# A change to a kernel

A Trainium2 kernel in raw Bass. Each change is traced through the code before it is run; then its result is given, and at the end why.

## The inputs

From the reference program:

~~~python
D_MODEL = 1024
BATCH = 1
SEQ = 256
DEPTH = 2
HEAD_DIM = 64
Q_BLOCK = 128
ROPE_THETA = 10000.0
NORM_EPS = 1e-6
A_HEADS = 8
A_KV_HEADS = 2
IDX_HEADS = 4
IDX_DIM = 64
DSA_TOPK = 256
B_HEADS = 8
B_KV_HEADS = 2
SWA_WINDOW = 128
C_HEADS = 8
C_KV_HEADS = 2
CMP_STRIDE = 16
CMP_LEN = 2 * CMP_STRIDE
CMP_HIDDEN = 128
SLC_BLOCK = 64
SLC_TOPN = 16
NSA_WINDOW = 512
D_HEADS = 8
Q_LORA = 256
KV_LORA = 128
NOPE_DIM = 64
ROPE_DIM = 32
V_DIM = 64
N_EVEN = (DEPTH + 1) // 2
N_ODD = DEPTH // 2
AB_SPLITS = (A_HEADS * HEAD_DIM, A_KV_HEADS * HEAD_DIM, A_KV_HEADS * HEAD_DIM, IDX_HEADS * IDX_DIM, IDX_DIM, IDX_HEADS, A_HEADS * HEAD_DIM, B_HEADS * HEAD_DIM, B_KV_HEADS * HEAD_DIM, B_KV_HEADS * HEAD_DIM, B_HEADS * HEAD_DIM)
AB_COLS = sum(AB_SPLITS)
AB_WIDTH = (A_HEADS + B_HEADS) * HEAD_DIM
CD_SPLITS = (C_HEADS * HEAD_DIM,) + (C_KV_HEADS * HEAD_DIM,) * 6 + (C_HEADS * 3, C_HEADS * HEAD_DIM, Q_LORA, KV_LORA, ROPE_DIM, D_HEADS * V_DIM)
DEPTH_2 = 1
N_MOD = 6
def setup_inputs(seed=0):
    out = dict(first_inputs(seed))
    for name, value in second_inputs(seed + 1).items():
        if name != "x":
            out[name + "_2"] = value
    return out
def setup_inputs(seed=0):
    import zlib
    import numpy as np
    out = dict(_drawn_inputs(seed))
    spreads = {}
    factors = {'a_qk_norm': 8.0,
     'a_kidx_norm': 3.982,
     'b_qk_norm': 8.0,
     'b_sinks': 64.0,
     'cd_norm': 4.69,
     'c_q_norm': 8.0,
     'c_k_norm': 8.0,
     'c_cmp_pe': 4.367,
     'd_q_lat_norm': 8.0,
     'd_kv_lat_norm': 7.853,
     'd_nope_norm': 8.0,
     'd_rope_norm': 8.0,
     'norm1_g_2': 40.739,
     'lambda_q1_2': 8.0,
     'lambda_k1_2': 8.0,
     'lambda_q2_2': 3.318,
     'lambda_k2_2': 8.0,
     'subln_g_2': 200.0,
     'pool_scale_2': 4.389,
     'norm2_g_2': 24.718,
     'b_router_group_2': 44.443,
     'b_router_expert_2': 48.363,
     'final_g_2': 25.505}
    for name, (base, spread) in spreads.items():
        noise = np.random.default_rng([zlib.crc32(name.encode()), seed]).standard_normal(out[name].shape)
        drawn = base * np.exp(spread * noise) if base else spread * noise
        out[name] = jnp.asarray(drawn.astype(out[name].dtype))
    for name, factor in factors.items():
        out[name] = (out[name] * factor).astype(out[name].dtype)
    return out
~~~

## The kernel

This version passes the check below. Parts that the changes do not touch are left out, as marked.

~~~python
import math
from contextlib import ExitStack
import numpy as np
import concourse.bass as bass
from concourse import mybir
P = 128
D = 1024
SEQ = 256
NT = SEQ // P
KD = D // P
HD = 64
NEG = -1.0e30
REMOVED = -3.0e38
EPS = 1e-6
TOPK_ROUNDS = min(256, SEQ // 4) // 8
N_CMP = SEQ // 16 - 1
NE = 32
FC = 4
CAP = 64
SLOTS = 6
SLOT = 4096
# ... lines 22 to 27 left out
CD_ORDER = [*((f"qc{h}", 64 * h, 64) for h in PAIRS), ("ks", 768, 128), ("kw", 1024, 128), ("kr", 2200, 32),
# ... lines 29 to 31 left out
            ("zc", 1304, 512), ("zd", 2232, 512), ("gc", 1280, 24)]
def columns(order):
    at, out = 0, {}
    for name, _, n in order:
        out[name] = at
        at += n
    return out, at
AB, AB_N = columns(AB_ORDER)
CD, CD_N = columns(CD_ORDER)
CONST_SIZES = [("ident", P), ("cos64", NT * 64), ("sin64", NT * 64), ("cos32", NT * 32), ("sin32", NT * 32),
               ("ccos", 64), ("csin", 64), ("cosE", NT * 16), ("sinE", NT * 16), ("causal", P), ("band", P),
               ("cmpmask", NT * 16), ("rank", 8), ("before", P), ("iota", CAP)]
SMALL_SIZES = [("ab_col", KD), ("cd_col", KD), ("qlat_col", 2), ("kvlat_col", 1), ("gain_ab", 5 * 64),
               ("gain_cd", 3 * 64), ("gain_kc", 64), ("gain_kr", 32), ("gain_dq", 96), ("gain_dk", 64),
               ("sinks", 8), ("pe", 32), ("subln", 128), ("pool_scale", 512), ("b_router", 36), ("lambdas", 256),
               ("c_col", KD)]
def offsets(sizes):
    at, out = 0, {}
    for name, n in sizes:
        out[name] = (at, n)
        at += n
# ... lines 53 to 59 stand in the diff
ALL_UNITS = [u for part in UNITS for u in part]
U0 = [0, 8, 16, 20, 24]
def build(nc, x, ab_w, ab_out_w, cd_w, cmp_w1, cmp_w2, uq_w, ukv_w, cd_out_w, ada_w, ada_b, in_w, pool_mt, pool_w,
          router_w, out_w, norm_rows, gate_w, up_w, down_w, consts, smalls, out):
    F32, BF16, U8 = mybir.dt.float32, mybir.dt.bfloat16, mybir.dt.uint8
    ALU, ACT, AX = mybir.AluOpType, mybir.ActivationFunctionType, mybir.AxisListType
    ctx = ExitStack()
    with ctx:
        def sb(name, shape, dt=F32):
            return ctx.enter_context(nc.sbuf_tensor(name, shape, dt))
# ... lines 70 to 84 left out
        def upto(name, n):
            return sem(name), before_stage.get(name, 0) + n
        def sem(name):
            name = stage_of.get(name, name)
            if name not in made:
                made[name] = ctx.enter_context(nc.semaphore("s_" + name))
            return made[name]
        ring = [sb(f"ring{i}", [P, SLOT]) for i in range(SLOTS)]
        X = sb("X", [P, NT, D])
        hT = sb("hT", [P, KD, SEQ])
        Y = sb("Y", [P, NT, AB_N])
        MOD = sb("MOD", [P, 6, D])
        QT = sb("QT", [P, 16, SEQ])
        PB = sb("PB", [P, 2, 1024])
        PTB = sb("PTB", [P, 2, 2, 512])
# ... lines 100 to 104 left out
        dmask = sb("dmask", [P, NT, SEQ], BF16)
        st = sb("st", [P, 64])
        st2 = sb("st2", [P, 64])
        rs = sb("rs", [P, 64])
# ... lines 109 to 113 left out
        sk = sb("sk", [P, 24 * 4])
        top8 = sb("top8", [P, 8])
        tmp = sb("tmp", [P, 512])
# ... lines 117 to 123 stand in the diff
        share = sb("share", [P, P])
        RW = sb("RW", [P, KD, 36])
        cs = sb("cs", [P, 2, KD])
        WT = sb("WT", [P, NT, NE])
        bank = [ctx.enter_context(nc.psum_tensor(f"bank{i}", [P, 512], F32)) for i in range(8)]
# ... lines 129 to 132 left out
        def const(name, rows=P):
            a, n = CO[name]
            return C[0:rows, a:a + n]
        def small(name, rows=P):
            a, n = SM[name]
            return SMB[0:rows, a:a + n]
        ident = const("ident")
        scrA = PB[:, :, :].rearrange("p a n -> p (a n)")
        scrB = PTB[:, :, :, :].rearrange("p a b n -> p (a b n)")
        Dq = hT[:, :, :].rearrange("p k n -> p (k n)")[:, 0:1536].rearrange("p (t n) -> p t n", t=NT)
        mod_flat = MOD[:, :, :].rearrange("p a n -> p (a n)")
        Dk = mod_flat[:, 3584:5120].rearrange("p (t n) -> p t n", t=NT)
# ... lines 145 to 150 left out
        def part(a, n, k=1):
# ... lines 152 to 161 left out
        chunks = []
        def rows(w, k):
            return w.rearrange("(p k) n -> p k n", k=k)
        def add_cols(tag, w, total, k=KD):
            for c in range(-(-total // 512)):
                n = min(512, total - 512 * c)
                chunks.append((f"{tag}{c}", [(0, k * n, k, rows(w, k)[:, :, 512 * c:512 * c + n])],
                               (f"{tag}_mm", 2 * c + 2)))
        def add_ada(lo, hi):
            for c in range(lo, hi):
                chunks.append((f"ada{c}", [(0, SLOT, KD, rows(ada_w, KD)[:, :, 512 * c:512 * c + 512])],
                               ("ada_mm", c + 1)))
        add_cols("abin", ab_w, AB_N)
# ... lines 175 to 183 stand in the diff
        add_ada(7, 11)
        chunks.append(("pool", [(0, 2048, 8, pool_mt), (2048, 512, 4, pool_w), (2560, D, 1, norm_rows[:, 1:2])],
                       ("G_rows", 2)))
        add_ada(11, 12)
        add_cols("wout", out_w, D)
        index = {c[0]: i for i, c in enumerate(chunks)}
        NFRONT = len(chunks)
        E0 = NFRONT % SLOTS
        loads_of = [0] * SLOTS
        level = []
        for i, c in enumerate(chunks):
            loads_of[i % SLOTS] += 16 * len(c[1])
# ... lines 196 to 201 stand in the diff
        def eslot(j):
            return (E0 + j) % SLOTS
        def ada_during(u):
            return [u] if u < 7 else {U0[3]: [7], U0[3] + 1: [8], U0[3] + 2: [9], U0[3] + 3: [10, 11]}.get(u, [])
        block = ctx.enter_context(nc.Block())
        def score_of(u, h):
            kind, g, t = ALL_UNITS[u]
            K = SEQ if (t or kind == "E") else P
            b = 2 * (u % 2)
            if K == P:
# ... lines 212 to 214 left out
        def _(sp):
            sp.dma_start(X[:, :, :], x.rearrange("(t p) n -> p t n", p=P)).then_inc(sem("ld_x"), 16)
            for i, (name, parts, _) in enumerate(chunks):
# ... lines 218 to 223 left out
                for off, n, k, src in parts:
                    dst = ring[i % SLOTS][:, off:off + n].rearrange("p (k n) -> p k n", k=k)
                    sp.dma_start(dst, src).then_inc(sem(f"slot{i % SLOTS}"), 16)
# ... lines 227 to 229 left out
                if name == "win3":
                    sp.wait_ge(*upto("pv", U0[3]))
# ... lines 232 to 259 left out
            sp.dma_start(out.rearrange("(t p) n -> p t n", p=P), X[:, :, :]).then_inc(sem("st"), 16)
            sp.wait_ge(*upto("st", 16))
# ... lines 262 to 266 left out
        def _(pool):
            pool.memset(mhalf[:, :], -0.5).then_inc(sem("half"), 1)
            pool.wait_ge(*upto("half", 1))
            for n, (name, a, k) in enumerate(ROOTS):
                r = N_CMP if name == "kc" else P
                pool.wait_ge(*upto("ms", n + 1))
                pool.tensor_tensor(rs[0:r, a:a + k], st2[0:r, a:a + k], mhalf[0:r, a:a + k], ALU.pow)\
                    .then_inc(sem("root"), 1)
        @block.scalar
        def _(act):
            def sumsq(src, dst, name, scratch):
                act.activation(scratch, src, ACT.Square, accum_out=dst).then_inc(sem(name), 1)
# ... lines 279 to 303 left out
            def exp_unit(u):
                kind, g, t = ALL_UNITS[u]
                K = SEQ if (t or kind == "E") else P
# ... lines 307 to 309 left out
                scale = 96 ** -0.5 if kind == "D" else 0.125
# ... lines 311 to 314 left out
                if kind == "B":
                    act.activation(sk[:, 4 * u:4 * u + 4], sk[:, 4 * u:4 * u + 4], ACT.Exp).then_inc(sem("sinkexp"), 1)
            def evac_PT(u):
# ... lines 318 to 322 left out
                act.activation(PTB[:, u % 2, 1, :], bank[5][:, :], ACT.Copy).then_inc(sem("ptA"), 1)
            def attention(part, ada=lambda u: ()):
                lo, hi = U0[part], U0[part + 1]
                exp_unit(lo)
                exp_unit(lo + 1)
                for u in range(lo, hi):
                    evac_PT(u)
                    for c in ada(u):
                        act.wait_ge(*upto("ada_mm", c + 1))
                        act.activation(ada_p, bank[7][:, :], ACT.Copy).then_inc(sem("ada_p"), 1)
                    if u + 2 < hi:
                        exp_unit(u + 2)
# ... lines 335 to 337 left out
            act.activation(cs[:, 1, :], small("c_col"), ACT.Silu).then_inc(sem("c_e"), 1)
            evac_T("abx", KD, lambda j: hT[:, j, :], lambda j: SEQ, lambda j: SMB[:, j:j + 1])
            for c in evac_cols("abin", AB_N, 4):
                if c in (2, 4):
# ... lines 342 to 345 left out
                    act.activation(scrA[:, 0:1344], Y[:, t, 0:1344], ACT.Square).then_inc(sem("ab_sq"), 1)
            for t in range(NT):
                act.wait_ge(*upto("abin_Pa" if t == 0 else "abin_Pv", 6))
                z = Y[:, t, AB["za"]:AB["za"] + 1024]
                act.activation(z, z, ACT.Silu).then_inc(sem("ab_z"), 1)
# ... lines 351 to 355 left out
            attention(0, ada_during)
            evac_T("abm", KD, lambda j: hT[:, j, :], lambda j: SEQ)
            act.wait_ge(*upto("about_x", 4))
            norm_rows_of_x("cd")
            evac_T("cdx", KD, lambda j: hT[:, j, :], lambda j: SEQ,
                   lambda j: SMB[:, SM["cd_col"][0] + j:SM["cd_col"][0] + j + 1])
            for c in evac_cols("cdin", CD_N, 3):
                if c in (2, 4):
                    t = c // 4
                    if t == 1:
# ... lines 366 to 378 stand in the diff
                act.activation(Dk[:, 0, :].rearrange("p (h d) -> p h d", h=8)[:, 4 * half:4 * half + 4, 0:64],
                               b3[:, :, 0:64], ACT.Copy).then_inc(sem("d_a"), 1)
                act.activation(Dv[:, 0, 256 * half:256 * half + 256].rearrange("p (h d) -> p h d", h=4),
                               b3[:, :, 64:128], ACT.Copy).then_inc(sem("d_a"), 1)
            act.wait_ge(*upto("kc_raw", 1))
            act.activation(kcv[0:N_CMP, 2, :], kcv[0:N_CMP, 0, :], ACT.Square).then_inc(sem("kc_sq"), 1)
            act.wait_ge(*upto("uq_mm", 2))
            act.activation(Dq[:, 0, 0:512], bank[0][:, :], ACT.Copy).then_inc(sem("d_a"), 1)
# ... lines 387 to 404 stand in the diff
            for t in range(NT):
                act.wait_ge(*upto("c_shift", t + 1))
                if t == 1:
                    act.wait_ge(*upto("c_pv", 1))
                act.activation(scrA[:, 128 * t:128 * t + 128], scrA[:, 128 * t:128 * t + 128], ACT.Exp, scale=0.125)\
                   .then_inc(sem("c_exp"), 1)
                for half in range(2):
# ... lines 412 to 417 stand in the diff
                act.wait_ge(*upto("dq_T", j + 1))
                act.activation(QT[0:96, 2 * j:2 * j + 2, :], bank[4 + j % 4][0:96, :], ACT.Copy)\
                   .then_inc(sem("dq_Ta"), 1)
            attention(2)
            evac_T("cdm", KD, lambda j: hT[:, j, :], lambda j: SEQ)
# ... lines 423 to 426 left out
            evac_T("e1x", KD, lambda j: hT[:, j, :], lambda j: SEQ)
            for c in evac_cols("win", 2048):
                pass
            for j in range(0, 4, 2):
                act.wait_ge(*upto("eq_T", j + 1))
                act.activation(QT[:, 2 * j:2 * j + 2, :], bank[4 + j % 4][:, :], ACT.Copy).then_inc(sem("eq_Ta"), 1)
            attention(3, ada_during)
            act.wait_ge(*upto("post", U0[4]))
            for t in range(NT):
                act.activation(scrA[:, 512 * t:512 * t + 512], Y[:, t, 0:512], ACT.Square).then_inc(sem("esub_sq"), 1)
# ... lines 437 to 445 left out
            def silu_gates(e, first=False):
                for c in range(FC):
# ... lines 448 to 450 left out
                    act.activation(sig[:, c, :], bank[c][:, 0:SEQ], ACT.Silu).then_inc(sem("hid_e"), 1)
# ... lines 452 to 457 left out
            def gathered_silu(e, first=False):
# ... lines 459 to 461 left out
                act.activation(SIG, bank[1][:, 0:256], ACT.Silu).then_inc(sem("g_sig"), 1)
            def take_hidden(e, first=False):
# ... lines 464 to 466 left out
                act.activation(HG, bank[3][:, 0:256], ACT.Copy).then_inc(sem("g_hc"), 1)
# ... lines 468 to 496 left out
        def _(v):
            count = {}
            def go(ins, name):
                ins.then_inc(sem(name), 1)
                count[name] = count.get(name, 0) + 1
            def link(ins, name="dve"):
# ... lines 503 to 512 stand in the diff
                    if col is None:
                        go(v.tensor_copy(dst(j), bank[4 + j % 4][:, 0:cols(j)]), tag + "_Tv")
                    else:
                        go(v.tensor_scalar(dst(j), bank[4 + j % 4][:, 0:cols(j)], col(j), None, ALU.mult), tag + "_Tv")
# ... lines 517 to 541 left out
            def heads(ap, n, d=HD):
                return ap.rearrange("p (h d) -> p h d", h=n)
            def bc_heads(ap, n, d=HD, rws=P):
                return ap.unsqueeze(1).to_broadcast([rws, n, d])
            def bc_dim(ap, n, d=HD, rws=P):
                return ap.unsqueeze(2).to_broadcast([rws, n, d])
            def rope(z, n, cos, sin, dim, a, b, last, rws=P):
                hf = dim // 2
                go(v.tensor_tensor(a, z, bc_heads(cos, n, dim, rws), ALU.mult), "dve")
                go(v.tensor_tensor(b[:, :, 0:hf], z[:, :, hf:dim], bc_heads(sin[:, 0:hf], n, hf, rws), ALU.mult), "dve")
                link(v.tensor_tensor(b[:, :, hf:dim], z[:, :, 0:hf], bc_heads(sin[:, hf:dim], n, hf, rws), ALU.mult))
                if last:
                    go(v.tensor_tensor(z, a, b, ALU.add), last)
                else:
                    link(v.tensor_tensor(z, a, b, ALU.add))
            def tab(name, t, n):
                a, _ = CO[name]
                return C[:, a + t * n:a + t * n + n]
            def gain_heads(z, name, runs):
                at = 0
                for i, n in enumerate(runs):
                    part, g = heads(z[:, 64 * at:64 * (at + n)], n), small(name)[:, 64 * i:64 * i + 64]
# ... lines 564 to 566 left out
            def max_unit(u):
                kind, g, t = ALL_UNITS[u]
                K = SEQ if (t or kind == "E") else P
                v.wait_ge(*upto("score", u + 1))
                o = slice(4 * u, 4 * u + 4)
                scale = 96 ** -0.5 if kind == "D" else 0.125
# ... lines 573 to 585 left out
                else:
                    go(v.tensor_scalar(nmx[:, o], mx[:, o], -scale, None, ALU.mult), "nmx")
# ... lines 588 to 591 left out
                go(v.tensor_copy(PTB[:, u % 2, 0, :], bank[4][:, :]), "ptV")
            def post(u):
                kind, g, t = ALL_UNITS[u]
# ... lines 595 to 601 stand in the diff
                if kind in "SW":
                    j = 1 if kind == "S" else 2
                    gt = gates[:, t, 12 * g:12 * g + 12].rearrange("p (r j) -> p r j", j=3)[:, :, j]
# ... lines 605 to 608 left out
                if kind == "E":
                    link(v.tensor_tensor(heads(tmp[:, :], 4, 128), heads(bank[6][:, :], 4, 128),
                                         bc_dim(rc[:, o], 4, 128), ALU.mult))
                    link(v.tensor_tensor(Y[:, t, 256 * g:256 * g + 256], tmp[:, 0:256], tmp[:, 256:512], ALU.add), "post")
                    return
                link(v.tensor_tensor(heads(tmp[:, 0:256], 4), heads(bank[6][:, 0:256], 4), bc_dim(rc[:, o], 4), ALU.mult))
                if kind in "SW":
                    dst = Y[:, t, 256 * g:256 * g + 256]
# ... lines 617 to 626 left out
            def attention(part, between=None):
                lo, hi = U0[part], U0[part + 1]
                max_unit(lo)
                max_unit(lo + 1)
                for u in range(lo, hi):
                    evac_PT(u)
                    if u + 2 < hi:
                        max_unit(u + 2)
                    if between is not None:
                        between(u)
                    post(u)
            def ada(c):
# ... lines 639 to 641 left out
                link(v.tensor_tensor(cols, cols, bank[7][:, :], ALU.add), "ada_v")
            def ada_rows(u):
                for c in ada_during(u):
                    ada(c)
                    if c == 9:
                        arrived(v, "pool")
# ... lines 648 to 653 stand in the diff
            go(v.tensor_copy(identb[:, :], ident), "masks")
            go(v.tensor_copy(causb[:, :], const("causal")), "masks")
            go(v.tensor_copy(bandb[:, :], const("band")), "masks")
            evac_T("abx", KD, lambda j: hT[:, j, :], lambda j: SEQ, lambda j: SMB[:, j:j + 1])
            v.wait_ge(*upto("c_e", 1))
            go(v.tensor_copy(silu_c[:, :, :], cs[:, 1, :].unsqueeze(2).to_broadcast([P, KD, 32])), "silu_c")
            go(v.memset(share[:, :], 1 / 32), "silu_c")
            evac_cols("abin", AB_N, 4)
            for t in range(NT):
# ... lines 663 to 665 left out
                root(21, 1.0 / HD)
                z = heads(Y[:, t, 0:1344], 21)
                link(v.tensor_tensor(z, z, bc_dim(rs[:, 0:21], 21), ALU.mult))
                gain_heads(Y[:, t, 0:1344], "gain_ab", (8, 8, 2, 2, 1))
                rope(heads(Y[:, t, 0:1600], 25), 25, tab("cos64", t, 64), tab("sin64", t, 64), 64,
                     heads(scrA[:, 0:1600], 25), heads(scrB[:, 0:1600], 25), "ab_scr")
            v.wait_ge(*upto("ab_scr", 2))
            for t in range(NT):
                go(v.tensor_copy(tmp[:, P * t:P * t + P].rearrange("p (a d) -> p a d", a=2),
                                 Y[:, t, AB["ki"]:AB["ki"] + 64].unsqueeze(1).to_broadcast([P, 2, 64])), "ki2")
            for j in range(1, 7, 2):
# ... lines 677 to 687 stand in the diff
                    if h == 0:
                        link(v.tensor_scalar(work, src, 0.0, wi[:, 0:1], ALU.max, ALU.mult))
# ... lines 690 to 703 stand in the diff
            evac_T("cdx", KD, lambda j: hT[:, j, :], lambda j: SEQ,
                   lambda j: SMB[:, SM["cd_col"][0] + j:SM["cd_col"][0] + j + 1])
            evac_cols("cdin", CD_N, 3)
            for t in range(NT):
                v.wait_ge(*upto("cd_sq", t + 1))
                v.wait_ge(*upto("cdin_Pa" if t == 0 else "cdin_Pv", 3))
                go(v.tensor_reduce(st[:, 0:12], heads(scrA[:, 0:768], 12), AX.X, ALU.add), "dve")
                go(v.tensor_reduce(st[:, 12:13], scrA[:, 768:800], AX.X, ALU.add), "dve")
                go(v.tensor_reduce(st[:, 13:14], scrA[:, 800:1056], AX.X, ALU.add), "dve")
                link(v.tensor_reduce(st[:, 14:15], scrA[:, 1056:1184], AX.X, ALU.add))
                link(v.tensor_scalar(st[:, 12:13], st[:, 12:13], 64 / 32, None, ALU.mult))
# ... lines 715 to 720 left out
                kr = Y[:, t, CD["kr"]:CD["kr"] + 32]
# ... lines 722 to 739 left out
                                           None, ALU.mult), "cdq_Tv")
            v.wait_ge(*upto("cdq_Ta", 3))
            a = SM["kvlat_col"][0]
# ... lines 743 to 753 stand in the diff
            v.wait_ge(*upto("kc_sq", 1))
            kc3 = heads(kcv[0:N_CMP, 0, :], 2)
            link(v.tensor_reduce(st[0:N_CMP, 0:2], heads(kcv[0:N_CMP, 2, :], 2), AX.X, ALU.add))
            root(2, 1.0 / HD, N_CMP)
            link(v.tensor_tensor(kc3, kc3, bc_dim(rs[0:N_CMP, 0:2], 2, 64, N_CMP), ALU.mult))
            link(v.tensor_tensor(kc3, kc3, bc_heads(small("gain_kc", N_CMP), 2, 64, N_CMP), ALU.mult))
            rope(kc3, 2, const("ccos", N_CMP), const("csin", N_CMP), 64, heads(tmp[0:N_CMP, 0:128], 2),
                 heads(tmp[0:N_CMP, 128:256], 2), "kc", N_CMP)
            v.wait_ge(*upto("kc_T", 1))
            go(v.tensor_copy(kcT[:, 0:N_CMP], bank[3][:, 0:N_CMP]), "kcT")
            v.wait_ge(*upto("uq_mm", 4))
            go(v.tensor_copy(Dq[:, 1, 0:512], bank[2][:, :]), "d_v")
            go(v.tensor_copy(Dq[:, 1, 512:768], bank[3][:, 0:256]), "d_v")
            for half in range(2):
                v.wait_ge(*upto("ukv_mm", half + 3))
                b3 = bank[6 + half][:, :].rearrange("p (h d) -> p h d", h=4)
# ... lines 770 to 792 stand in the diff
                v.wait_ge(*upto("cd_z", t + 1))
                link(v.tensor_scalar(gates[:, t, :], gates[:, t, :], 1.0, None, ALU.add))
                link(v.reciprocal(gates[:, t, :], gates[:, t, :]))
            cm = CO["cmpmask"][0]
            for t in range(NT):
                v.wait_ge(*upto("c_score", t + 1))
                pc = scrA[:, 128 * t:128 * t + 128].rearrange("p (h n) -> p h n", h=8)
                for g in range(2):
                    src = bank[2 * t + g][:, 0:64].rearrange("p (h n) -> p h n", h=4)
                    link(v.tensor_tensor(pc[:, 4 * g:4 * g + 4, 0:N_CMP], src[:, :, 0:N_CMP],
                                         bc_heads(C[:, cm + 16 * t:cm + 16 * t + N_CMP], 4, N_CMP), ALU.add))
                link(v.tensor_reduce(st[:, 0:8], pc[:, :, 0:N_CMP], AX.X, ALU.max))
                link(v.tensor_scalar(st[:, 0:8], st[:, 0:8], NEG * 1e-10, None, ALU.max))
                link(v.memset(pc[:, :, N_CMP:16], NEG))
                link(v.tensor_tensor(pc[:, :, 0:N_CMP], pc[:, :, 0:N_CMP], bc_dim(st[:, 0:8], 8, N_CMP), ALU.subtract), "c_shift")
                v.wait_ge(*upto("c_exp", t + 1))
                link(v.tensor_reduce(st[:, 8:16], pc[:, :, 0:N_CMP], AX.X, ALU.add))
                link(v.tensor_scalar(st[:, 8:16], st[:, 8:16], 1e-30, None, ALU.max))
                link(v.reciprocal(st[:, 16:24], st[:, 8:16]))
                link(v.tensor_tensor(st[:, 16:24], st[:, 16:24],
# ... lines 813 to 819 stand in the diff
            attention(2)
            evac_T("cdm", KD, lambda j: hT[:, j, :], lambda j: SEQ)
            add_x("cdout")
            a = SM["lambdas"][0]
            for i in range(2):
                link(v.tensor_tensor_reduce(tmp[:, 0:64], SMB[:, a + 128 * i:a + 128 * i + 64],
                                            SMB[:, a + 128 * i + 64:a + 128 * i + 128], 1.0, 0.0, ALU.mult, ALU.add,
# ... lines 827 to 829 left out
            link(v.tensor_scalar(lam[:, 5:6], lam[:, 4:5], LAMBDA_INIT, -1.0, ALU.add, ALU.mult))
# ... lines 831 to 866 left out
            rank = const("rank")
# ... lines 868 to 911 left out
            iota = const("iota")
            def dense_experts():
# ... lines 914 to 916 left out
                with v.Fori(0, NE) as e:
# ... lines 918 to 921 left out
                    for j in range(4):
                        t, c = j // 2, j % 2
                        a = yacc[t][:, 512 * c:512 * c + 512]
                        v.scalar_tensor_tensor(out=a, in0=bank[4 + j][:, :], scalar=WT[:, t, bass.ds(e, 1)], in1=a,
                                               op0=ALU.mult, op1=ALU.add).then_inc(sem("acc"), 1)
# ... lines 927 to 1009 left out
        def _(pe):
# ... lines 1011 to 1026 left out
            def project(tag, total, evac="Y"):
                for c in range(-(-total // 512)):
                    n = min(512, total - 512 * c)
                    arrived(pe, f"{tag}{c}")
                    w = weights(f"{tag}{c}")[:, 0:KD * n].rearrange("p (k n) -> p k n", k=KD)
                    for t in range(NT):
# ... lines 1033 to 1035 left out
                        for k in range(KD):
                            ins = pe.matmul(bank[j % 4][:, 0:n], hT[:, k, t * P:(t + 1) * P], w[:, k, :],
                                            start=(k == 0), stop=(k == KD - 1))
                        ins.then_inc(sem(tag + "_mm"), 1)
            def score_unit(u):
                kind, g, t = ALL_UNITS[u]
# ... lines 1042 to 1047 stand in the diff
                    if kind in "AB":
                        q, k = (0, 8) if kind == "A" else (4, 9)
                        lhs, rhs = QT[rows_, q + h, t * P:(t + 1) * P], QT[rows_, k, 0:K]
                    elif kind in "SW":
                        lhs, rhs = QT[rows_, h, t * P:(t + 1) * P], QT[rows_, 4 if kind == "S" else 5, 0:K]
                    elif kind == "D":
                        lhs, rhs = QT[0:96, 4 * g + h, t * P:(t + 1) * P], QT[0:96, 8 + 4 * g + h, 0:K]
                    else:
                        r = slice(64 * (h // 2), 64 * (h // 2) + 64)
                        lhs, rhs = QT[r, 2 * g + h % 2, t * P:(t + 1) * P], QT[r, 4 + 2 * g + h % 2, 0:K]
# ... lines 1058 to 1078 left out
            def finish_unit(u, hi, ada_chunks):
                kind, g, t = ALL_UNITS[u]
                nb = 2 if (t or kind == "E") else 1
                K = nb * P
# ... lines 1083 to 1107 left out
            def attention(part, ada_chunks=lambda u: ()):
                lo, hi = U0[part], U0[part + 1]
                score_unit(lo)
                score_unit(lo + 1)
                for u in range(lo, hi):
                    finish_unit(u, hi, ada_chunks(u))
# ... lines 1114 to 1143 left out
            for t in range(NT):
                K = P * (t + 1)
                for h in (0, 2, 1, 3):
                    r = slice(64 * (h % 2), 64 * (h % 2) + 64)
# ... lines 1148 to 1154 stand in the diff
            pe.wait_ge(*upto("post", U0[1]))
            transpose_rows("abm", AB["za"])
            project("about", D)
# ... lines 1158 to 1161 left out
            cq = CD["cq"]
            kinds = [pair(CD["qc0"], j) for j in range(4)] + [tr(CD["ks"]), tr(CD["kw"]), tr(CD["kc0"]), tr(CD["kc1"])]
            transposes("cdq", [sum(kinds[2 * i:2 * i + 2], []) for i in range(4)] + [tr(CD["ckv"])] +
                       [[Y[:, t, cq + k:cq + 256:2] for k in range(2) for t in range(NT)]])
            pe.wait_ge(*upto("cdq_Ta", 3))
# ... lines 1167 to 1182 stand in the diff
                for half in range(2):
# ... lines 1184 to 1194 stand in the diff
            def latent_queries(t):
                for b, cols in ((2 * t, slice(0, 512)), (2 * t + 1, slice(512, 768))):
                    for k in range(2):
# ... lines 1198 to 1202 left out
            pe.transpose(bank[3][:, 0:N_CMP], kcv[0:N_CMP, 0, :], ident[0:N_CMP, 0:N_CMP]).then_inc(sem("kc_T"), 1)
# ... lines 1204 to 1207 left out
            pe.wait_ge(*upto("d_v", 6))
# ... lines 1209 to 1215 left out
            for t in range(NT):
# ... lines 1217 to 1219 left out
                for half in range(2):
                    for h in range(4):
                        a = P * t + 64 * half + 16 * h
                        ins = pe.transpose(bank[4 + half][0:N_CMP, h * P:(h + 1) * P], scrA[:, a:a + N_CMP], ident)
# ... lines 1224 to 1227 left out
                for h in range(8):
                    ins = pe.matmul(bank[6][:, 64 * h:64 * h + 64], scrB[0:N_CMP, P * h:P * h + P],
                                    kcv[0:N_CMP, 1, 64 * (h // 4):64 * (h // 4) + 64], start=True, stop=True)
                ins.then_inc(sem("c_pv"), 1)
            pe.wait_ge(*upto("c_done", 2))
# ... lines 1233 to 1238 stand in the diff
            attention(2)
            pe.wait_ge(*upto("post", U0[3]))
            transpose_rows("cdm", CD["zc"])
# ... lines 1242 to 1305 left out
            before = const("before")
            pe.matmul(bank[2][:, 0:NE], before, MK[:, 0, :], start=True, stop=True).then_inc(sem("place"), 1)
# ... lines 1308 to 1409 left out
def shape_constants():
# ... lines 1411 to 1418 left out
    pos = np.arange(SEQ)
    c = {"ident": np.eye(P, dtype=f), "rank": np.broadcast_to(8.0 - np.arange(8), (P, 8))}
# ... lines 1421 to 1423 left out
    c["cos64"], c["sin64"], c["cos32"], c["sin32"] = tiles(c64), tiles(s64), tiles(c32), tiles(s32)
    c["cosE"], c["sinE"] = tiles(cE), tiles(sE)
    n = np.arange(N_CMP)
    cc, cs = tables(n * 16 + 31, 64, 10000.0)
    c["ccos"], c["csin"] = (np.concatenate([a, np.zeros((P - N_CMP, 64), f)]) for a in (cc, cs))
    q, k = np.arange(P)[:, None], np.arange(P)[None, :]
    c["before"] = np.where(q < k, 1.0, 0.0)
    c["iota"] = np.broadcast_to(np.arange(CAP), (P, CAP))
    c["causal"] = np.where(k > q, NEG, 0.0)
    c["band"] = np.where(k <= q, NEG, 0.0)
    m = np.zeros((SEQ, 16))
    m[:, :N_CMP] = np.where(n[None, :] * 16 + 31 > pos[:, None], NEG, 0.0)
    c["cmpmask"] = tiles(m)
    packed = np.concatenate([np.asarray(c[name], f) for name, _ in CONST_SIZES], axis=1)
    mt = np.zeros((P, NT * 4, SEQ), f)
    for g, w in enumerate((2, 4, 8, 16)):
        left = w // 2
        full = np.zeros((SEQ, SEQ))
# ... lines 1442 to 1448 left out
def kernel(**inputs):
# ... lines 1450 to 1457 left out
    w1 = a["c_cmp_w1"][0].reshape(2, 32, 64, 128).transpose(0, 2, 1, 3).reshape(P, 32, 128)
# ... lines 1459 to 1492 left out
~~~

## The check

Each version is built for the chip and then run in the instruction-level simulator with its race detector on. The run must end, and the outputs must be finite and agree with the reference within bounds. A version can fail by a data race, a semaphore race, a deadlock, NaN or inf, wrong values, a read of memory that it has not written, or a refusal by the build. The simulator fills memory that was never written with NaN and refuses most reads of bytes that still belong to an earlier tile.

## Change 1, to the kernel above

~~~diff
--- before.py
+++ after.py
@@ -53,7 +53,7 @@
     return out, at
 CO, CO_N = offsets(CONST_SIZES)
 SM, SM_N = offsets(SMALL_SIZES)
-UNITS = ([("A", g, t) for t in range(NT) for g in range(2)] + [("B", g, t) for t in range(NT) for g in range(2)],
+UNITS = ([("B", g, t) for t in range(NT) for g in range(2)] + [("A", g, t) for t in range(NT) for g in range(2)],
          [("S", g, t) for t in range(NT) for g in range(2)] + [("W", g, t) for t in range(NT) for g in range(2)],
          [("D", g, t) for t in range(NT) for g in range(2)],
          [("E", g, t) for t in range(NT) for g in range(2)])
@@ -117,7 +117,7 @@
         gates = sb("gates", [P, NT, 24])
         kcv = sb("kcv", [P, 3, 128])
         kcT = sb("kcT", [P, 16])
-        hcT = sb("hcT", [P, 2, 32])
+        hcT = sb("hcT", [P, 64])
         lam = sb("lam", [P, 8])
         rt = sb("rt", [P, 5, 36])
         silu_c = sb("silu_c", [P, KD, 32])
@@ -175,9 +175,10 @@
         add_ada(0, 7)
         add_cols("about", ab_out_w, D)
         add_cols("cdin", cd_w, CD_N)
-        chunks.append(("cmpw", [(0, SLOT, 32, cmp_w1)], ("cmp_hid", 2)))
+        chunks.append(("cmpw", [(0, SLOT, 32, cmp_w1)], ("cmp_hid", 1)))
         chunks.append(("lat", [(0, 1536, 2, rows(uq_w, 2)), (1536, 1024, 1, rows(ukv_w, 1)),
                                (2560, 128, 2, cmp_w2)], ("uq_mm", 4)))
+        chunks.append(("scratch", [], ("d_scr", 2)))
         add_cols("cdout", cd_out_w, D)
         chunks.append(("rows", [(0, D, 1, norm_rows[:, 0:1]), (D, D, 1, norm_rows[:, 2:3])], ("final_row", 1)))
         add_cols("win", in_w, 2048)
@@ -196,6 +197,8 @@
             level.append(loads_of[i % SLOTS])
         def weights(name):
             return ring[index[name] % SLOTS]
+        Dsq = weights("scratch")[:, 0:2560].rearrange("p (t n) -> p t n", t=NT)
+        Drope = [weights("scratch")[:, 2560 + 256 * i:2816 + 256 * i] for i in range(2)]
         def arrived(eng, name):
             i = index[name]
             eng.wait_ge(*upto(f"slot{i % SLOTS}", level[i]))
@@ -366,13 +369,18 @@
                         act.wait_ge(*upto("cd_scr", 1))
                     act.wait_ge(*upto("cdin_Pa" if t == 0 else "cdin_Pv", 3))
                     act.activation(scrA[:, 0:1184], Y[:, t, 0:1184], ACT.Square).then_inc(sem("cd_sq"), 1)
+            for t in range(NT):
+                act.wait_ge(*upto("cdin_Pa" if t == 0 else "cdin_Pv", 6))
+                z = Y[:, t, CD["zc"]:CD["zc"] + 1024]
+                act.activation(z, z, ACT.Silu).then_inc(sem("cd_z"), 1)
             for j in range(0, 5, 2):
                 act.wait_ge(*upto("cdq_T", j + 1))
                 act.activation(QT[:, 2 * j:2 * j + (2 if j < 4 else 1), :], bank[4 + j % 4][:, 0:512 if j < 4 else 256],
                                ACT.Copy).then_inc(sem("cdq_Ta"), 1)
-            for i in range(2):
-                act.wait_ge(*upto("cmp_hid", i + 1))
-                act.activation(hcT[:, i, 0:30], bank[i][:, 0:30], ACT.Silu).then_inc(sem("cmp_h"), 1)
+            act.wait_ge(*upto("cmp_hid", 1))
+            act.activation(tmp[:, 0:128], bank[0][:, 0:128], ACT.Copy).then_inc(sem("cmp_c"), 1)
+            act.wait_ge(*upto("cmp_t", 1))
+            act.activation(hcT[:, :], bank[1][:, 0:64], ACT.Silu).then_inc(sem("cmp_h"), 1)
             for half in range(2):
                 act.wait_ge(*upto("ukv_mm", half + 1))
                 b3 = bank[4 + half][:, :].rearrange("p (h d) -> p h d", h=4)
@@ -387,18 +395,6 @@
             act.activation(Dq[:, 0, 512:768], bank[1][:, 0:256], ACT.Copy).then_inc(sem("d_a"), 1)
             act.wait_ge(*upto("d_a", 6))
             for t in range(NT):
-                if t == 1:
-                    act.wait_ge(*upto("d_v", 6))
-                    act.wait_ge(*upto("d_scr", 1))
-                act.activation(scrA[:, 0:768], Dq[:, t, :], ACT.Square).then_inc(sem("d_sq"), 1)
-                act.activation(scrA[:, 768:1280].rearrange("p (h d) -> p h d", h=8),
-                               Dk[:, t, :].rearrange("p (h d) -> p h d", h=8)[:, :, 0:64], ACT.Square)\
-                   .then_inc(sem("d_sq"), 1)
-            for t in range(NT):
-                act.wait_ge(*upto("d_scr", 2))
-                z = Y[:, t, CD["zc"]:CD["zc"] + 1024]
-                act.activation(z, z, ACT.Silu).then_inc(sem("cd_z"), 1)
-            for t in range(NT):
                 act.wait_ge(*upto("gc", t + 1))
                 act.activation(gates[:, t, :], gates[:, t, :], ACT.Exp, scale=-1.0)\
                    .then_inc(sem("cd_ez"), 1)
@@ -412,6 +408,12 @@
                     act.wait_ge(*upto("c_T", 2 * t + half + 1))
                     act.activation(scrB[0:N_CMP, 512 * half:512 * half + 512], bank[4 + half][0:N_CMP, :], ACT.Copy)\
                        .then_inc(sem("c_Ta"), 1)
+            act.wait_ge(*upto("d_v", 6))
+            for t in range(NT):
+                act.activation(Dsq[:, t, 0:768], Dq[:, t, :], ACT.Square).then_inc(sem("d_sq"), 1)
+                act.activation(Dsq[:, t, 768:1280].rearrange("p (h d) -> p h d", h=8),
+                               Dk[:, t, :].rearrange("p (h d) -> p h d", h=8)[:, :, 0:64], ACT.Square)\
+                   .then_inc(sem("d_sq"), 1)
             act.wait_ge(*upto("c_done", 2))
             attention(1)
             for j in range(0, 8, 2):
@@ -503,10 +505,14 @@
                 go(ins, name)
                 v.wait_ge(*upto(name, count[name]))
             roots = [0]
-            def root(k, scale, rws=P):
+            def means(k, scale, rws=P):
                 go(v.tensor_scalar(st2[0:rws, 0:k], st[0:rws, 0:k], scale, EPS, ALU.mult, ALU.add), "ms")
+            def rooted():
                 roots[0] += 1
                 v.wait_ge(*upto("root", roots[0]))
+            def root(k, scale, rws=P):
+                means(k, scale, rws)
+                rooted()
             def evac_T(tag, n, dst, cols, col=None):
                 for j in range(1, n, 2):
                     v.wait_ge(*upto(tag + "_T", j + 1))
@@ -595,7 +601,7 @@
                 o = slice(4 * u, 4 * u + 4)
                 v.wait_ge(*upto("exp", 4 * u + 4))
                 if kind == "B":
-                    v.wait_ge(*upto("sinkexp", (u - 4) + 1))
+                    v.wait_ge(*upto("sinkexp", u + 1))
                     link(v.tensor_tensor(sm[:, o], sm[:, o], sk[:, o], ALU.add))
                 link(v.tensor_scalar(sm[:, o], sm[:, o], 1e-30, None, ALU.max))
                 link(v.reciprocal(rc[:, o], sm[:, o]))
@@ -648,6 +654,31 @@
                         link(v.scalar_tensor_tensor(out=MOD[:, 4, :], in0=MOD[:, 4, :], scalar=1.0,
                                                     in1=weights("pool")[:, 2560:2560 + D], op0=ALU.add, op1=ALU.mult),
                              "G_rows")
+            def latent_sums(t):
+                v.wait_ge(*upto("d_sq", 2 * t + 2))
+                sq = Dsq[:, t, 0:768].rearrange("p (h d) -> p h d", h=8)
+                go(v.tensor_reduce(st[:, 0:8], sq[:, :, 0:64], AX.X, ALU.add), "dve")
+                link(v.tensor_reduce(st[:, 8:16], sq[:, :, 64:96], AX.X, ALU.add))
+                go(v.tensor_reduce(st[:, 16:24], heads(Dsq[:, t, 768:1280], 8), AX.X, ALU.add), "dve")
+                link(v.tensor_scalar(st[:, 8:16], st[:, 8:16], 2.0, None, ALU.mult))
+                means(24, 1.0 / HD)
+            def latent_norm(t):
+                q3, k3 = heads(Dq[:, t, :], 8), heads(Dk[:, t, :], 8)
+                rooted()
+                go(v.tensor_tensor(q3[:, :, 0:64], q3[:, :, 0:64], bc_dim(rs[:, 0:8], 8), ALU.mult), "dve")
+                go(v.tensor_tensor(q3[:, :, 64:96], q3[:, :, 64:96], bc_dim(rs[:, 8:16], 8, 32), ALU.mult), "dve")
+                link(v.tensor_tensor(k3[:, :, 0:64], k3[:, :, 0:64], bc_dim(rs[:, 16:24], 8), ALU.mult))
+            def latent_rope(t):
+                q3, k3 = heads(Dq[:, t, :], 8), heads(Dk[:, t, :], 8)
+                go(v.tensor_tensor(q3, q3, bc_heads(small("gain_dq"), 8, 96), ALU.mult), "dve")
+                go(v.tensor_copy(k3[:, :, 64:96], bc_heads(Y[:, t, CD["kr"]:CD["kr"] + 32], 8, 32)), "dve")
+                link(v.tensor_tensor(k3[:, :, 0:64], k3[:, :, 0:64], bc_heads(small("gain_dk"), 8), ALU.mult))
+                rope(q3[:, :, 64:96], 8, tab("cos32", t, 32), tab("sin32", t, 32), 32,
+                     heads(Drope[0], 8), heads(Drope[1], 8), "d_scr")
+            def latents_during(u):
+                n = u - U0[1]
+                if n < 6:
+                    (latent_sums, latent_norm, latent_rope)[n % 3](n // 3)
             scale_x("ab")
             v.wait_ge(*upto("ld_s", 16))
             v.wait_ge(*upto("ld_c", 16))
@@ -677,11 +708,13 @@
                 v.wait_ge(*upto("abq_T", j + 1))
                 go(v.tensor_copy(QT[:, 2 * j:2 * j + 2, :], bank[4 + j % 4][:, :]), "abq_Tv")
             v.wait_ge(*upto("ab_z", NT))
+            def index_scores(t):
+                return hT[:, t, 0:P * (t + 1)]
             for t in range(NT):
                 K = P * (t + 1)
                 wi = Y[:, t, AB["wi"]:AB["wi"] + 4]
                 link(v.tensor_scalar(wi, wi, (64 * 4) ** -0.5, None, ALU.mult))
-                work, part = scrA[:, 0:K], scrB[:, 0:K]
+                work, part = index_scores(t), hT[:, 2, 0:K]
                 v.wait_ge(*upto("idx", t + 1))
                 for h in range(4):
                     src = bank[2 * t + h % 2][:, (h // 2) * SEQ:(h // 2) * SEQ + K]
@@ -690,14 +723,21 @@
                     else:
                         link(v.tensor_scalar(part, src, 0.0, wi[:, h:h + 1], ALU.max, ALU.mult))
                         link(v.tensor_tensor(work, work, part, ALU.add))
-                link(v.tensor_tensor(scrA[:, K - P:K], scrA[:, K - P:K], const("causal"), ALU.add), "idx_v")
-                for r in range(TOPK_ROUNDS):
-                    link(v.max(top8[:, :], work))
-                    link(v.match_replace(work, top8[:, :], work, REMOVED))
-                link(v.tensor_scalar(work, work, -2.0e38, NEG, ALU.is_gt, ALU.mult))
-                link(v.tensor_tensor(scrA[:, K - P:K], scrA[:, K - P:K], const("causal"), ALU.add))
-                link(v.tensor_copy(dmask[:, t, 0:K], work), "dmask")
-            attention(0, ada_rows)
+                link(v.tensor_tensor(work[:, K - P:K], work[:, K - P:K], const("causal"), ALU.add), "idx_v")
+            def topk_during(u):
+                if u < 4:
+                    t = u // 2
+                    work = index_scores(t)
+                    for r in range(TOPK_ROUNDS // 2):
+                        link(v.max(top8[:, :], work))
+                        link(v.match_replace(work, top8[:, :], work, REMOVED))
+                    if u % 2:
+                        K = P * (t + 1)
+                        link(v.tensor_scalar(work, work, -2.0e38, NEG, ALU.is_gt, ALU.mult))
+                        link(v.tensor_tensor(work[:, K - P:K], work[:, K - P:K], const("causal"), ALU.add))
+                        link(v.tensor_copy(dmask[:, t, 0:K], work), "dmask")
+                ada_rows(u)
+            attention(0, topk_during)
             evac_T("abm", KD, lambda j: hT[:, j, :], lambda j: SEQ)
             add_x("about")
             scale_x("cd")
@@ -743,11 +783,15 @@
             link(v.tensor_scalar(QT[:, 8, :], QT[:, 8, :], SMB[:, a:a + 1], None, ALU.mult), "kvlat")
             pe = small("pe")
             cin = QT[:, 6:8, :].rearrange("p g (n l) -> p g n l", l=16)
+            cmp_x = [scrB[:, 1024 * half:1024 * half + 512].rearrange("p (g n l) -> p g n l", g=2, l=16)
+                     for half in range(2)]
+            go(v.memset(cmp_x[1][:, :, 15, :], 0.0), "cmp_in")
             for half in range(2):
                 for g in range(2):
-                    dst = scrB[:, 1024 * half + 256 * g:1024 * half + 256 * g + 256].rearrange("p (n l) -> p n l", l=16)
-                    go(v.tensor_tensor(dst, cin[:, g], pe[:, 16 * half:16 * half + 16].unsqueeze(1)
-                                       .to_broadcast([P, 16, 16]), ALU.add), "cmp_in")
+                    n = 16 - half
+                    go(v.tensor_tensor(cmp_x[half][:, g, 0:n, :], cin[:, g, half:16, :],
+                                       pe[:, 16 * half:16 * half + 16].unsqueeze(1).to_broadcast([P, n, 16]), ALU.add),
+                       "cmp_in")
             v.wait_ge(*upto("cmp_out", 1))
             go(v.tensor_copy(kcv[0:N_CMP, 0, :], bank[2][0:N_CMP, 0:128]), "kc_raw")
             go(v.tensor_copy(kcv[0:N_CMP, 1, :], bank[2][0:N_CMP, 128:256]), "vc")
@@ -770,23 +814,6 @@
                 go(v.tensor_copy(heads(Dk[:, 1, :], 8)[:, 4 * half:4 * half + 4, 0:64], b3[:, :, 0:64]), "d_v")
                 go(v.tensor_copy(heads(Dv[:, 1, 256 * half:256 * half + 256], 4), b3[:, :, 64:128]), "d_v")
             for t in range(NT):
-                v.wait_ge(*upto("d_sq", 2 * t + 2))
-                sq = scrA[:, 0:768].rearrange("p (h d) -> p h d", h=8)
-                q3, k3 = heads(Dq[:, t, :], 8), heads(Dk[:, t, :], 8)
-                go(v.tensor_reduce(st[:, 0:8], sq[:, :, 0:64], AX.X, ALU.add), "dve")
-                link(v.tensor_reduce(st[:, 8:16], sq[:, :, 64:96], AX.X, ALU.add))
-                go(v.tensor_reduce(st[:, 16:24], heads(scrA[:, 768:1280], 8), AX.X, ALU.add), "dve")
-                link(v.tensor_scalar(st[:, 8:16], st[:, 8:16], 2.0, None, ALU.mult))
-                root(24, 1.0 / HD)
-                go(v.tensor_tensor(q3[:, :, 0:64], q3[:, :, 0:64], bc_dim(rs[:, 0:8], 8), ALU.mult), "dve")
-                go(v.tensor_tensor(q3[:, :, 64:96], q3[:, :, 64:96], bc_dim(rs[:, 8:16], 8, 32), ALU.mult), "dve")
-                link(v.tensor_tensor(k3[:, :, 0:64], k3[:, :, 0:64], bc_dim(rs[:, 16:24], 8), ALU.mult))
-                go(v.tensor_tensor(q3, q3, bc_heads(small("gain_dq"), 8, 96), ALU.mult), "dve")
-                go(v.tensor_copy(k3[:, :, 64:96], bc_heads(Y[:, t, CD["kr"]:CD["kr"] + 32], 8, 32)), "dve")
-                link(v.tensor_tensor(k3[:, :, 0:64], k3[:, :, 0:64], bc_heads(small("gain_dk"), 8), ALU.mult))
-                rope(q3[:, :, 64:96], 8, tab("cos32", t, 32), tab("sin32", t, 32), 32,
-                     heads(scrA[:, 0:256], 8), heads(scrB[:, 0:256], 8), "d_scr")
-            for t in range(NT):
                 go(v.tensor_scalar(gates[:, t, :], Y[:, t, CD["gc"]:CD["gc"] + 24], -80.0, None, ALU.max), "gc")
             for t in range(NT):
                 v.wait_ge(*upto("cd_ez", t + 1))
@@ -813,7 +840,7 @@
                                      gates[:, t, :].rearrange("p (h j) -> p h j", j=3)[:, :, 0], ALU.mult))
                 v.wait_ge(*upto("c_pv", t + 1))
                 link(v.tensor_tensor(heads(Y[:, t, 0:512], 8), heads(bank[6][:, :], 8), bc_dim(st[:, 16:24], 8), ALU.mult), "c_done")
-            attention(1)
+            attention(1, latents_during)
             for j in range(1, 8, 2):
                 v.wait_ge(*upto("dq_T", j + 1))
                 go(v.tensor_copy(QT[0:96, 2 * j:2 * j + 2, :], bank[4 + j % 4][0:96, :]), "dq_Tv")
@@ -1042,6 +1069,8 @@
                 K = SEQ if (t or kind == "E") else P
                 if u >= 2:
                     pe.wait_ge(*upto("exp", 4 * (u - 1)))
+                if kind == "A":
+                    pe.wait_ge(*upto("dmask", t + 1))
                 rows_ = slice(64 * g, 64 * g + 64)
                 for h in range(4):
                     dst = score_of(u, h)
@@ -1148,7 +1177,7 @@
                     ins = pe.matmul(bank[2 * t + h % 2][:, (h // 2) * SEQ:(h // 2) * SEQ + K],
                                     QT[r, 10 + h // 2, t * P:(t + 1) * P], QT[r, 12, 0:K], start=True, stop=True)
                 ins.then_inc(sem("idx"), 1)
-            pe.wait_ge(*upto("dmask", 2))
+            pe.wait_ge(*upto("idx_v", 2))
             pe.wait_ge(*upto("silu_c", 2))
             attention(0, ada_during)
             pe.wait_ge(*upto("ada_v", 7))
@@ -1167,16 +1196,17 @@
             pe.wait_ge(*upto("cdq_Tv", 4))
             pe.wait_ge(*upto("kvlat", 1))
             arrived(pe, "cmpw")
-            pe.wait_ge(*upto("cmp_in", 4))
+            pe.wait_ge(*upto("cmp_in", 5))
             w1 = weights("cmpw")[:, :].rearrange("p (l h) -> p l h", l=32)
-            cin = [scrB[:, 1024 * half:1024 * half + 512].rearrange("p (g n l) -> p g n l", g=2, l=16) for half in range(2)]
-            for i in range(2):
-                r = slice(64 * i, 64 * i + 64)
-                for l in range(32):
-                    half = l // 16
-                    ins = pe.matmul(bank[i][:, 0:30], w1[r, l, :], cin[half][r, :, half:half + N_CMP, l % 16],
-                                    start=(l == 0), stop=(l == 31))
-                ins.then_inc(sem("cmp_hid"), 1)
+            cin = [scrB[:, 1024 * half:1024 * half + 512].rearrange("p (n l) -> p n l", l=16) for half in range(2)]
+            for l in range(0, 32, 2):
+                half = l // 16
+                for odd in range(2):
+                    for i in range(2):
+                        r, o = slice(64 * i, 64 * i + 64), 64 * i + 32 * odd
+                        ins = pe.matmul(bank[0][o:o + 32, 0:128], cin[half][r, :, l % 16 + odd],
+                                        w1[r, l + odd, :], start=(l == 0), stop=(l == 30))
+            ins.then_inc(sem("cmp_hid"), 1)
             arrived(pe, "lat")
             lat = weights("lat")
             for t in range(NT):
@@ -1184,11 +1214,18 @@
                     pe.matmul(bank[4 + 2 * t + half][:, :], QT[:, 8, t * P:(t + 1) * P],
                               lat[:, 1536 + 512 * half:2048 + 512 * half], start=True, stop=True)\
                       .then_inc(sem("ukv_mm"), 1)
-            pe.wait_ge(*upto("cmp_h", 2))
+            pe.wait_ge(*upto("cmp_c", 1))
+            for i in range(2):
+                for odd in range(2):
+                    r = slice(64 * i + 32 * odd, 64 * i + 32 * odd + 32)
+                    ins = pe.matmul(bank[1][:, 32 * i:32 * i + 32], tmp[r, 0:128], ident[r, r], start=(odd == 0),
+                                    stop=(odd == 1))
+            ins.then_inc(sem("cmp_t"), 1)
+            pe.wait_ge(*upto("cmp_h", 1))
             for i in range(2):
                 for g in range(2):
                     ins = pe.matmul(bank[2][0:N_CMP, 128 * i + 64 * g:128 * i + 64 * g + 64],
-                                    hcT[:, i, N_CMP * g:N_CMP * g + N_CMP], lat[:, 2560 + 64 * i:2624 + 64 * i],
+                                    hcT[:, 32 * i + 16 * g:32 * i + 16 * g + N_CMP], lat[:, 2560 + 64 * i:2624 + 64 * i],
                                     start=True, stop=True)
             ins.then_inc(sem("cmp_out"), 1)
             uq = lat[:, 0:1536].rearrange("p (k n) -> p k n", k=2)
@@ -1233,6 +1270,7 @@
             attention(1)
             pe.wait_ge(*upto("post", U0[2]))
             heads96 = [[src[:, t, 96 * h:96 * h + 96] for t in range(NT)] for src in (Dq, Dk) for h in range(8)]
+            pe.wait_ge(*upto("d_scr", 2))
             transposes("dq", [sum(heads96[2 * i:2 * i + 2], []) for i in range(8)])
             pe.wait_ge(*upto("dq_Ta", 4))
             pe.wait_ge(*upto("dq_Tv", 4))
~~~

### Trace

1. Hunks, in order.
- `UNITS`: B units become u=0..3, A units u=4..7.
- `hcT`: [P,2,32] becomes [P,64].
- Chunks: `cmpw` is released at `cmp_hid` 1; an empty chunk `scratch` is released at `d_scr` 2.
- `Dsq`, `Drope`: views of that ring slot.
- ScalarE: z Silu moves earlier; bank 0 is copied to `tmp` (`cmp_c`); Silu from bank 1 (`cmp_t`, `cmp_h`).
- ScalarE: the old squares and their `d_v`/`d_scr` waits are removed.
- ScalarE: squares into `Dsq` after `d_v` 6.
- `root` splits into `means` and `rooted`.
- The `sinkexp` wait becomes u+1.
- Latent norm runs inside attention(1).
- Index scores move into `hT`.
- Top-k runs inside attention(0).
- `cmp_x`: memset plus shifted adds, `cmp_in`.
- The old latent block is removed; `latents_during` is passed.
- PE: `dmask` wait per A unit; `idx_v` 2 replaces `dmask` 2.
- PE: new matmuls into banks 0 and 1; new `hcT` slices.
- PE: `d_scr` 2 before the `dq` transposes.

2. Unit order. Can the `dmask` waits close a cycle? `TOPK_ROUNDS` is 8, run as 4+4 per tile. `dmask` reaches 1 in `between(1)` and 2 in `between(3)`. `between(1)` follows `max_unit(3)`, which needs only B scores. `between(3)` follows `max_unit(5)`, and unit 5 (t=0) needs `dmask` 1. Units 6 and 7 need 2. The place where `finish_unit` issues later scores is left out. The printed waits form no cycle. `sinkexp` counts 1..4 for u=0..3, which matches u+1.

3. Index scores in `hT[:,0,0:128]`, `hT[:,1,0:256]`, `hT[:,2,0:K]`. The first write is `tensor_scalar(work, src, ...)` at h=0, after `idx` t+1. The `abin` matmuls that read `hT` precede the `idx` matmuls. The Trainium skill, "PSUM — Partial Sum Buffer", states that matmuls complete in program order. The next writer is the `abm` evacuation, behind `post` 8. PE reuses banks 0-3 after `idx_v` 2, and each `idx_v` follows linked reads of those banks. Both ends are ordered.

4. Ring. AB_N is 2884 and CD_N is 2744, six chunks each. Indices: abin 0-5, ada 6-12, about 13-14, cdin 15-20, cmpw 21, lat 22, scratch 23, cdout 24-25, rows 26, win 27-30. `scratch` is slot 5, last held by cdin2. ScalarE writes `Dsq` after `d_v` 6, which follows `ukv_mm` 4, later on PE than every `cdin` matmul. `Drope` ends at 3072, inside 4096. The next tenant is chunk 29, and the release entry is `d_scr` 2, which is reached. `cmp_hid` now counts to 1, as its entry says. The SP wait lines 218-223 are left out.

5. Moved Silu. It waits `cdin_Pa` or `cdin_Pv` 6, one count per chunk. It touches zc and zd, 1024 columns, and gc lies after them. The dropped `d_scr` wait guarded nothing in those columns.

6. Removed blocks. `scrA` and `scrB` lose the latent writes. ScalarE's `c_Ta` copies into `scrB` follow its own `cmp_hid` 1 wait, so PE has finished with `cmp_x`. `act.wait_ge(d_a, 6)` stays and covers the t=0 squares; `d_v` 6 covers t=1. PE lines 1204-1215 are mostly left out.

7. Latents. n=0..5 gives sums, norm, rope for t=0 and then t=1. `d_sq` reaches 4 before ScalarE enters attention(1), so the waits for 2 and 4 pass. The two 24-wide roots still follow the `kc` root, so the `ms`/`root` sequence is kept. `rs` for t=1 is rewritten after `ms`, which follows the linked reads of `latent_norm(0)`. `Dq` sits in `hT` until `cdm`. PE transposes it after `d_scr` 2.

8. `cmp_x`. half=0 writes n=0..15. half=1 writes n=0..14 from `cin[:, g, 1:16]`, and the memset fills n=15. The five writes are disjoint and PE waits `cmp_in` 5. All 512 columns of both views are written.

9. Bank 0 matmuls, operands. lhsT `cin[half][r, :, l%16+odd]` is 64×32, rhs `w1[r, l+odd, :]` is 64×128, and the output is 32×128. Trip l=0 in issue order:
- odd0, i0: rows 0-63 into partitions 0-31.
- odd0, i1: rows 64-127 into partitions 64-95.
- odd1, i0: rows 0-63 into partitions 32-63.
- odd1, i1: rows 64-127 into partitions 96-127.
l=16 switches to half 1 with index 0/1; l=30 uses 14/15 and `w1` 30/31, with stop. Do four open groups clear each other's bits? Each owns one quadrant, and a start clears only the quadrants it writes, so accumulation is sound.

10. Bank 0, row tiles. Consecutive matmuls alternate between row tile 0 and row tile 64, all into bank 0, and no semaphore wait lies among the 64. The removed code gave each row tile its own `bank[i]`. The PSUM page quotes AWS that different row tiles cannot access one bank at the same time and that software must synchronise them. Its measured collision is for one bank and quadrant, and these outputs differ in quadrant. This breaks the rule as quoted per bank, though not the measured form.

11. Bank 1 matmuls. `tmp[:, 0:128]` is written by ScalarE after `cmp_hid` 1 and read after `cmp_c` 1. `ident[r, r]` starts on the same partition as `tmp[r]`. The trips:
- i0, odd0: rows 0-31 into `bank[1][:, 0:32]`, start.
- i0, odd1: rows 32-63 into `bank[1][:, 0:32]`, accumulate.
- i1, odd0: rows 64-95 into `bank[1][:, 32:64]`, start.
- i1, odd1: rows 96-127 into `bank[1][:, 32:64]`, accumulate.
The second start clears bits only of a group already issued in full, so the arithmetic alone would be right. Does program order separate the writes? The Trainium skill, "TensorE: Matmul & The Clock Gate", shows matmuls of distinct row groups running concurrently, starting about 4 ns apart; in-order start and end does not prevent overlap. Here four row tiles write bank 1 on all four quadrants, in pairs on the same bytes, 32 fp32 columns each. The only increment is `cmp_t` on the last, and no wait stands between them. This is exactly the collision case: different row tiles of one tiling mode, one bank and quadrant.

12. Remaining places. `hcT[:, 0:64]` is fully written after `cmp_t` 1. Slices `32*i+16*g` run 0:15, 16:31, 32:47, 48:63, matching the g·16+n layout. The later `uq` writes to banks 0 and 1 follow PE's `cmp_c` and `cmp_h` waits. The `kc` rope overwrites `tmp` after `kc_sq`, which descends from `cmp_out` and so from `cmp_t`. Output and operand starts are 0/32/64/96, all legal tile positions.

13. Weighing. Counts, slots, shapes and cross-engine waits close on the printed lines. The fault is among TensorE's own writes: row tiles share a bank with nothing ordering them. The bank 0 loop of step 10 is met first and conflicts if the rule is taken per bank. The bank 1 loop of step 11 follows shortly and conflicts per bank and quadrant on every schedule. Both are PSUM bank conflicts, so the forecast is a data race report in this compression stage; a refusal at build is the lesser alternative.

Verdict before the run: it fails with a data race (chance of passing: 17 in 100).

### Result

The version failed with a data race.

~~~text
PsumBankConflict: PSUM bank conflict (core 0): PE WRITE(bank1) and the earlier PE WRITE(bank1) both use PSUM bank 1, partitions 0-31, and nothing orders them: the earlier instruction is PE instruction #628 and engine PE is only synchronized with PE instructions through #623. PSUM collision: two Tensor Engine matmuls from different row tiles (stationary operands at SBUF partitions 0 and 32, tiling mode 32x128) write the same PSUM bank quadrant (partitions 0-127 and 0-127) without ordering. The PE array runs different row tiles of one tiling mode concurrently; on trn2 this is NRT error 1004 (PSUM_COLLISION) at 4 or more fp32 columns per matmul and silently wrong sums at 1-2 columns.
Prior Instruction I-3127 :  PE Matmult wait:S[s_cmp_c]>=1 out=[dt.float32@bank1_set:[[512, 128], [1, 32]]] in=[dt.float32@C_set:[[1192, 32], [1, 32]], dt.float32@tmp_set:[[512, 32], [1, 128]]] start_tensor_calc=True stop_tensor_calc=False tile_size=(32, 128) tile_position=(0, 0) 
Current Instruction I-3128 :  PE Matmult out=[dt.float32@bank1_set:[[512, 128], [1, 32]]] in=[dt.float32@C_set+38176:[[1192, 32], [1, 32]], dt.float32@tmp_set+16384:[[512, 32], [1, 128]]] start_tensor_calc=False stop_tensor_calc=True tile_size=(32, 128) tile_position=(32, 0) 
~~~

## Trying a fix

Step 11 found it: `I-3127` and `I-3128` are its i=0 matmuls, odd=0 and odd=1, row tiles (0, 0) and (32, 0), both writing `bank[1][:, 0:32]`. The repair can sum both halves from one row tile; full-height matmuls against selected `ident` columns do so.

~~~diff
--- before.py
+++ after.py
@@ -1216,9 +1216,8 @@
                       .then_inc(sem("ukv_mm"), 1)
             pe.wait_ge(*upto("cmp_c", 1))
-            for i in range(2):
-                for odd in range(2):
-                    r = slice(64 * i + 32 * odd, 64 * i + 32 * odd + 32)
-                    ins = pe.matmul(bank[1][:, 32 * i:32 * i + 32], tmp[r, 0:128], ident[r, r], start=(odd == 0),
-                                    stop=(odd == 1))
+            halves = ident.rearrange("p (i o m) -> p i o m", i=2, o=2)
+            for odd in range(2):
+                ins = pe.matmul(bank[1][:, 0:64], tmp[:, 0:128], halves[:, :, odd, :], start=(odd == 0),
+                                stop=(odd == 1))
             ins.then_inc(sem("cmp_t"), 1)
             pe.wait_ge(*upto("cmp_h", 1))
~~~

Both matmuls now use all 128 rows, so no second row tile writes bank 1. The selected `ident` columns are 0-31 and 64-95, then 32-63 and 96-127; their sum gives column 32*i+m both halves, and `cmp_t` still counts 1. The removed compression loop already paired a three-dimensional moving operand with a flat output. Bank 0 drew no report before this point and keeps one row tile per quadrant. A later fault among the moved latents remains the main risk. Chance of passing: 77 in 100.

The patched version passed the check.

The run confirms that the bank 1 row tiles were the fault and that nothing hidden behind them fails the check; the patched version was not run on a chip. The patch cures the fault: both matmuls now use one full-height row tile and give the same sums. It gives up the four small row tiles. The bank 0 loop still has two row tiles in one bank and was left as it was.

## Why change 1 failed

Row tiles of one tiling mode run concurrently, so two of them must not write one bank quadrant unordered; PE program order is not enough. The Trainium skill, "PSUM — Partial Sum Buffer", measured error 1004 for this at 4 or more fp32 columns, so a chip would be harmed too (not run). Before the change each row tile of the compression wrote its own `bank[i]`. On a chip the bank 0 loop stays unsettled (not run).

The trace in hindsight. Step 11 decided it, and it holds. The result settles the doubt of steps 10 and 13 for the checker: the bank 0 loop, issued earlier, raised nothing and stands in the patched version, because its row tiles share no quadrant. Step 13 left that loop as a possible first conflict, although step 11 held the certain one. The build did not refuse the kernel. Steps 2, 4, 5 and 6 rested partly on left-out lines: `finish_unit`, the column orders and SP waits, the `cdin_Pa`/`cdin_Pv` counts, and the PE waits around `d_v` 6. The patched version leaves the code of those places unchanged.

To carry over. When a change issues matmuls whose operands start at different SBUF partitions (0, 32, 64, 96), list the bank and output quadrants of each. Different row tiles of one tiling mode that write the same bank quadrant can collide unless the later one is ordered after the completion of the earlier, since PE program order does not keep them from overlapping.
